# A change to a kernel

A Trainium2 kernel in raw Bass. Each change is traced through the code before it is run; then its result is given, and at the end why.

## The inputs

From the reference program:

~~~python
D_MODEL = 2048
BATCH = 1
SEQ = 256
DEPTH = 1
CHUNK = 64
PLE_DIM = 256
EPS = 1e-6
ATT_HEAD_DIM = 64
ATT_WIDTH = D_MODEL // 2
ATT_HEADS = ATT_WIDTH // ATT_HEAD_DIM
BAND_CHUNKS = 9
MAX_REL_DIST = 256
GLA_HEADS = 4
GLA_WIDTH = D_MODEL // 2
GLA_DV = GLA_WIDTH // GLA_HEADS
GLA_KEY_WIDTH = GLA_WIDTH // 2
GLA_DK = GLA_KEY_WIDTH // GLA_HEADS
GLA_GATE_RANK = 16
GLA_GATE_TAU = 16.0
MIX_WIDTH = ATT_WIDTH + GLA_WIDTH
IN_SPLITS = (ATT_WIDTH, ATT_WIDTH, ATT_WIDTH,
             GLA_KEY_WIDTH, GLA_KEY_WIDTH,
             GLA_WIDTH, GLA_WIDTH,
             GLA_GATE_RANK)
IN_PROJ_WIDTH = sum(IN_SPLITS)
D_FF = 5632
CONV_WIDTH = 3
HEAD_DIM = 64
A_Q_HEADS = 16
A_KV_HEADS = 4
A_GROUP = A_Q_HEADS // A_KV_HEADS
WINDOW = 128
B_HEADS = 16
BLOCK = 128
D_FF_2 = ((8 * D_MODEL // 3 + 255) // 256) * 256
A_Q_W = A_Q_HEADS * HEAD_DIM
A_KV_W = A_KV_HEADS * HEAD_DIM
B_W = B_HEADS * HEAD_DIM
IN_WIDTH = sum(IN_SPLITS_2)
_drawn_inputs = setup_inputs
def setup_inputs(seed=0):
    out = dict(first_inputs(seed))
    for name, value in second_inputs(seed + 1).items():
        if name != "x":
            out[name + "_2"] = value
    return out
def setup_inputs(seed=0):
    import zlib
    import numpy as np
    out = dict(_drawn_inputs(seed))
    spreads = {}
    factors = {'b_ffn_conv': 3.537,
     'norm_ple_w': 6.219,
     'norm_mix_g_2': 5.25,
     'sink_logits_2': 34.841,
     'norm_ffn_g_2': 4.071,
     'norm_final_g_2': 7.633}
    for name, (base, spread) in spreads.items():
        noise = np.random.default_rng([zlib.crc32(name.encode()), seed]).standard_normal(out[name].shape)
        drawn = base * np.exp(spread * noise) if base else spread * noise
        out[name] = __import__('jax').numpy.asarray(drawn.astype(out[name].dtype))
    for name, factor in factors.items():
        out[name] = (out[name] * factor).astype(out[name].dtype)
    return out
~~~

## The kernel

This version passes the check below. Parts that the changes do not touch are left out, as marked.

~~~python
from collections import namedtuple
from contextlib import ExitStack
import concourse.bass as bass
from concourse import mybir
F32 = mybir.dt.float32
F32R = mybir.dt.float32r
ACT = mybir.ActivationFunctionType
ALU = mybir.AluOpType
AXX = mybir.AxisListType.X
P = 128
T = 256
TB = T // P
D = 2048
KT = D // P
# ... lines 15 to 19 left out
HEADS = 16
PAIRS = HEADS // 2
# ... lines 22 to 25 left out
GLA_DV = 256
# ... lines 27 to 38 left out
FKT = FF // P
# ... lines 40 to 46 left out
C_OUT1 = C_IN1 + GATE1 // NT * 8
C_UP1 = C_OUT1 + D // NT * 8
C_DOWN1 = C_UP1 + 2 * FF // NT * 8
C_PROJ = C_DOWN1
C_PLE = C_PROJ + D // NT
C_IN2 = C_PLE + D // NT * 8
C_BR = C_IN2 + 8704 // NT * 8
C_OUT2 = C_BR + D // NT * 8
C_UP2 = C_OUT2 + D // NT * 8
# ... lines 56 to 68 left out
G_Y1 = G_X1 + 8
G_F1 = G_Y1 + 4
G_P = G_F1 + 8
G_PLE = G_P + 1
G_X2 = G_PLE + 8
G_M2 = G_X2 + 8
G_F2 = G_M2 + 8
X_PLE, X_NORM = 0, 4
N_IN1, N_F1, N_PLE, N_END1, N_IN2, N_F2, N_END2 = range(7)
# ... lines 78 to 95 left out
def landed(n):
    return sum(2 if m < C_OUT1 and (m - C_IN1) // 8 in QK_TILES else 1 for m in range(n % RING, n + 1, RING))
# ... lines 98 to 103 left out
Quad = namedtuple("Quad", "n half step j seven entry loads reused slots emptied rounded summed split opens ends")
def quads(stages, slots, between):
    made, loads = [], [0] * ENTRIES
    multiplied, rounded, summed, split = DOWN1[:4]
    for first_half, orders, at_end in stages:
        if made:
            multiplied, rounded, summed, split = [n + more for n, more in zip((multiplied, rounded, summed, split), between)]
        filled, at, behind = [0] * slots, FIRST_SLOT, [0] * ENTRIES
        for half, order in enumerate(orders):
            sevens = [i for i, (_, seven) in enumerate(order) if seven]
            for i, (j, seven) in enumerate(order):
# ... lines 115 to 131 left out
                made.append(Quad(len(made), first_half + half, i, j, seven, e, loads[e], behind[e], places, emptied,
                                 rounded, summed, split, i == group[0], i == group[-1]))
                behind[e] = split + 1
# ... lines 135 to 141 left out
    sevens, eights = iter(sevens), iter(eights)
# ... lines 143 to 180 left out
OUT_SEVENS, PLE_SEVENS = 2, 2
OUT_MERGES, PLE_MERGES = 8, 8
OUT1 = Counts(0, 0, 0, 0, 0, 0)
DOWN1 = behind_counts(OUT1, OUT_SEVENS, OUT_MERGES)
ACT_STEPS = 10
SLOTS, FIRST_SLOT, ENTRIES = 15, 4, 3
# ... lines 187 to 191 left out
UP_BETWEEN = [sum(n) for n in zip(out_counts(PLE_SEVENS), out_counts(OUT_SEVENS), UP_COUNTS)]
QUADS = quads(((0, ORDERS[0], True), (2, ORDERS[1], False)), SLOTS, UP_BETWEEN)
QUADS1, QUADS2 = QUADS[:2 * PER_HALF], QUADS[2 * PER_HALF:]
LAST = QUADS1[-1]
PLE = Counts(multiplied_by(LAST.n), LAST.rounded + 1, LAST.summed, LAST.split + 1, DOWN1.copied + 2, DOWN1.merged + 16)
OUT2 = behind_counts(PLE, PLE_SEVENS, PLE_MERGES)
UP_USED, UP_ROUNDED, UP_SUMMED, UP_SPLIT, UP_COPIED, UP_MERGED = behind_counts(OUT2, OUT_SEVENS, OUT_MERGES)
# ... lines 199 to 208 left out
def two_blocks_kernel(nc, x, p, norm_mix_w, w_in, rel_bias, w_gate_up, b_gate, gla_norm_w, w_out, norm_ffn_w,
# ... lines 210 to 212 left out
    with ctx:
# ... lines 214 to 236 left out
        A = sb("A", [P, KT, 2, T], F32R)
        AH, AL = A[:, :, 0, :], A[:, :, 1, :]
# ... lines 239 to 249 left out
        base = place[0] + (-place[0]) % 512
# ... lines 251 to 285 left out
        gnw = sb("gnw", [P, GLA_DV // P], at=o2 + 32000)
        QT1 = sb("QT1", [P, PAIRS, T], at=o1)
        KT1 = sb("KT1", [P, PAIRS, T], at=o2)
# ... lines 289 to 295 left out
        ZH = sb("ZH", [P, KT, T], F32R, at=o1)
        ZL = sb("ZL", [P, KT, T], F32R, at=o2)
# ... lines 298 to 310 left out
        SR = sb("SR", [P, 2, 7 * P], at=tail)
# ... lines 312 to 328 left out
        ASH = sb("ASH", [P, 2, 4 * P], F32R, at=base + (FKT + 32) * T * 4)
        ASL = sb("ASL", [P, 2, 4 * P], F32R, at=base + 32 * T * 4)
        ASF = sb("ASF", [P, 2, 4 * P], at=base + 32 * T * 4)
# ... lines 332 to 343 left out
        buffers1 = out_buffers("out1", OUT_SEVENS, base + 8192, (base + 28672, o2 + 16384), base + 16384, o2 + 24576, base)
        buffers_ple = out_buffers("ple", PLE_SEVENS, base + 28672, (free2, free2 + 8192), free2 + 16384, free2 + 22528,
                                  free2 + 28672)
        ple_gate = sb("ple_gate", [P, TB, NT], at=o3 + 4096)
        buffers2 = out_buffers("out2", OUT_SEVENS, free2, (base + (FKT + 36) * T * 4, free2 + TB * 2 * D * 4), tail,
# ... lines 349 to 362 left out
        QT2 = sb("QT2", [P, PAIRS, T], at=stationary + 16384)
# ... lines 364 to 375 left out
        QK3 = sb("QK3", [P, PAIRS, 2, T], at=stationary + 16384)
# ... lines 377 to 388 left out
        MH = sb("MH", [P, KT, T], F32R, at=base)
        ML = sb("ML", [P, KT, T], F32R, at=base + 16384)
# ... lines 391 to 398 left out
        turned, turned_hi, turned_lo = sem("turned"), sem("turned_hi"), sem("turned_lo")
# ... lines 400 to 430 left out
        o_full, o_hi, o_lo = sem("o_full"), sem("o_hi"), sem("o_lo")
# ... lines 432 to 450 left out
        q_hi, q_sum, q_lo, q_used = sem("q_hi"), sem("q_sum"), sem("q_lo"), sem("q_used")
# ... lines 452 to 457 left out
        def gain(w, kt):
            return gnw[:, kt % 2:kt % 2 + 1] if w is gnw else nw[:, w, kt:kt + 1]
# ... lines 460 to 499 left out
        def _(sp):
# ... lines 501 to 552 left out
            out_weights(w_out, C_OUT1, OUT1, OUT_SEVENS)
# ... lines 554 to 578 left out
            for q in QUADS1:
# ... lines 580 to 585 left out
                if q.half == 1 and q.step == 12:
# ... lines 587 to 595 left out
            out_weights(w_ple_gate, C_PLE, PLE, PLE_SEVENS)
# ... lines 597 to 600 left out
            out_weights(w_out2, C_OUT2, OUT2, OUT_SEVENS)
# ... lines 602 to 712 left out
        def _(pe):
            def chunk(H, L, kt, base, j, a, first, last, it=None, per=0, into=acc):
# ... lines 715 to 717 left out
                for k in range(CHUNK_KT):
                    if n < 2:
                        pe.wait_ge(*((first_lo, n + 1), (lo_done, n + 1))[k])
                    if n == 0:
                        pe.wait_ge(*((first_xlo, 1), (turned_lo, 1))[k])
                    for tb in range(TB):
# ... lines 724 to 726 left out
                        pe.matmul(o, H[:, kt + k, cols], WH[:, s, k], start=begin, stop=False)
                        pe.matmul(o, H[:, kt + k, cols], WL[:, s, k], start=False, stop=False)
                        mm = pe.matmul(o, L[:, kt + k, cols], WH[:, s, k], start=False, stop=end)
                mm.then_inc(chunk_used, 1)
            def tile(H, L, nk, base, j0, a, count, it=None, per=0, each=1, kt0=0, between=None, groups=None, into=acc):
                if into is acc:
                    pe.wait_ge(acc_free[a], count if it is None else count + each * it)
                for q in range(nk // CHUNK_KT):
                    if groups is not None and base + j0 + q:
                        pe.wait_ge(turned_lo, groups + kt0 // 2 + q + 1)
                    chunk(H, L, kt0 + CHUNK_KT * q, base, j0 + q, a, q == 0, q == nk // CHUNK_KT - 1, it, per, into)
                    if between is not None:
                        between(q)
            def turn(src, group, gs, ready=None, every=False):
                for g in gs:
# ... lines 742 to 746 left out
                    if n >= 4:
                        pe.wait_ge(turned_lo, n - 3)
# ... lines 749 to 760 left out
            def turned_tile(src, group, H, L, nk, base, a, count, ready=None, ahead=False, also=None):
# ... lines 762 to 770 left out
                tile(H, L, nk, base, 0, a, count, groups=group, between=rest)
            def out_seven(H, L, n, j, k, sevens, closes, o, buffers, free):
                cols, first, last = [slice(tb * P, (tb + 1) * P) for tb in range(TB)], k == 0, k == sevens - 1
                wh, wl, sh, sl = four(WH, n), four(WL, n), buffers.high, buffers.low[k % 2]
# ... lines 775 to 778 left out
                def raw(into, kt, tb, h, l, begin, end):
                    return product(into, H[:, kt, cols[tb]], L[:, kt, cols[tb]], h, l, begin, end)
                def summed(into, m, h, l, begin, end):
                    at = slice(m * P, (m + 1) * P)
                    return product(into, buffers.ah[:, j, at], buffers.al[:, j, at], h, l, begin, end)
# ... lines 784 to 797 left out
            def out_tiles(src, group, H, L, base, count, ready, o, sevens, buffers, banks_read, after):
                order, places = out_order(sevens), out_places(sevens)
                last = [max(i for i, (r, j) in enumerate(order) if r == role and j >= sevens) for role in range(2)]
                turned_tile(src, group, H, L, KT, base, 0, pair(count, 0), ready, True)
                pe.wait_ge(acc_free[1], pair(count, 1))
                for i, (role, j) in enumerate(order):
                    if i in places:
                        out_seven(H, L, base + 8 + i, j, places.index(i), sevens, i == places[-1] and i > last[0], o, buffers,
                                  pair(count, 0) + 1)
                    elif i - 1 not in places:
                        chunk(H, L, 2 * j, base + 8, i, 1 - role, i == 0,
                              (i == last[role] and (role or i > places[-1]), i == last[role]))
                def behind(q):
                    if q == 0:
                        pe.wait_ge(merged, o.merged + banks_read)
                    after(q)
                tile(H, L, KT, base, 24, 1, pair(count, 1) + 1, between=behind)
# ... lines 815 to 870 left out
            tile(AH, AL, KT, C_IN1, 0, 0, A_IN1, groups=G_X1, between=turn_next)
# ... lines 872 to 968 left out
            def band_slot(s):
# ... lines 970 to 973 left out
                if p is not None:
                    if p >= 2:
                        pe.wait_ge(o_lo, p - 1)
# ... lines 977 to 998 left out
            for n in range(1, GATE1 // NT):
                tile(AH, AL, KT, C_IN1 + 8 * n, 0, n % 2, A_IN1 + n // 2,
                     between=lambda q: in1_slot(8 * n + q))
            pe.wait_ge(o_lo, PAIRS)
            out_tiles(y1_cols, G_Y1 - 4, ZH, ZL, C_OUT1, A_OUT1, lambda n: (yg_done, n - 1), OUT1, OUT_SEVENS,
                      buffers1, 8, turn_ahead(x_cols, G_F1, slices_of(A_OUT1), 2, 6))
# ... lines 1005 to 1034 left out
            def last_groups(q):
                if q == 1:
                    turn(x_cols, G_F1, [6, 7], slices_of(A_OUT1))
                if q < 3:
                    pe.wait_ge(turned_lo, G_F1 + 2 * q + 4)
# ... lines 1040 to 1045 left out
            pe.wait_ge(turned_lo, G_F1 + 2)
# ... lines 1047 to 1092 left out
            def free_banks(q):
                if q.half % 2 and q.step == 0:
# ... lines 1095 to 1122 left out
            def projected(n):
# ... lines 1124 to 1128 left out
                pe.wait_ge(turned_lo, G_P + 1)
# ... lines 1130 to 1137 left out
            for n in range(D // NT):
                turn(x_cols, G_PLE, [n], whole_slices(0))
                projected(n)
            out_tiles(x_cols, G_PLE, AH, AL, C_PLE, A_PLE, whole_slices(0), PLE, PLE_SEVENS, buffers_ple, 5,
# ... lines 1142 to 1145 left out
            def turn_window(q):
                if q >= 4:
                    pe.wait_ge((qk_copied, qk_copied_v)[q % 2], PAIRS // 2 + (q - 4) // 2 + 1)
                if q < 4:
                    turn_four(PAIRS + q, lambda b, tb: PQ[:, tb, QA2 + (2 * q + b) * P:QA2 + (2 * q + b + 1) * P], q)
                else:
                    pe.wait_ge(kd_done, 7)
                    turn_four(PAIRS + q,
# ... lines 1154 to 1156 left out
            def window_slot(s):
# ... lines 1158 to 1160 left out
                if p is not None:
                    turn_weights(p, PAIRS + p, PB2, 1)
                p = pair_at(WINDOW_SLOTS, s)
                if p is not None:
                    if p == 0:
                        pe.wait_ge(qk_copied, PAIRS // 2 + 3)
                        pe.wait_ge(qk_copied_v, PAIRS // 2 + 3)
                    if p >= 2:
                        pe.wait_ge(o_lo, PAIRS + p - 1)
                    scores(p, PAIRS + p, QT2, KT2, lambda h: h // GROUP)
# ... lines 1171 to 1175 left out
                if q >= 0:
                    if q in (0, 2):
                        pe.wait_ge(o_lo, 2 * PAIRS - 1 + q // 2)
                    if q >= 4:
                        pe.wait_ge((qk_copied, qk_copied_v)[q % 2], PAIRS // 2 + 3 + (q - 4) // 2 + 1)
                    turn_four(PAIRS + 6 + q,
# ... lines 1182 to 1202 left out
            def stick_slot(s):
# ... lines 1204 to 1207 left out
                if p is not None:
                    pe.wait_ge((qk_copied, qk_copied_v)[p % 2], PAIRS // 2 + 3 + p // 2 + 1)
                    if p >= 2:
                        pe.wait_ge(o_lo, 2 * PAIRS + p - 1)
                    elif p == 0:
                        pe.wait_ge(qk_copied, PAIRS // 2 + 7)
                        pe.wait_ge(qk_copied_v, PAIRS // 2 + 7)
# ... lines 1215 to 1226 left out
            pe.wait_ge(o_lo, 3 * PAIRS)
            tile(AH, AL, KT // 2, C_BR, 0, 0, A_BR[0], into=tp)
            tile(AH, AL, KT // 2, C_BR, 4, 1, A_BR[1], kt0=KT // 2)
            with pe.Fori(1, D // NT - 1) as i:
                tile(AH, AL, KT // 2, C_BR, 0, 0, A_BR[0], i, 8)
                tile(AH, AL, KT // 2, C_BR, 4, 1, A_BR[1], i, 8, kt0=KT // 2)
# ... lines 1233 to 1237 left out
            tile(AH, AL, KT // 2, C_BR + 8 * n, 0, 0, A_BR[0] + n)
            tile(AH, AL, KT // 2, C_BR + 8 * n, 4, 1, A_BR[1] + n, kt0=KT // 2,
                 between=turn_ahead(m_cols, G_M2, slices_merged, 0))
            out_tiles(m_cols, G_M2, MH, ML, C_OUT2, A_OUT2, slices_merged, OUT2, OUT_SEVENS, buffers2, 8,
                      turn_ahead(x_cols, G_F2, slices_of(A_OUT2), 2))
# ... lines 1243 to 1256 left out
            turned_tile(x_cols, G_F2, AH, AL, KT, C_UP2, 0, A_UP2[0], slices_of(A_OUT2), ahead=True)
            tile(AH, AL, KT, C_UP2, 8, 1, A_UP2[1])
            def gate_up_seven(it, i, j, k, opens, ends, closes):
# ... lines 1260 to 1265 left out
                def raw(o, kt, tb, h, l, begin, end):
                    return product(o, AH[:, kt, cols[tb]], AL[:, kt, cols[tb]], h, l, begin, end)
# ... lines 1268 to 1285 left out
            def with_sevens(it):
# ... lines 1287 to 1289 left out
                for i, (a, j) in enumerate(order):
# ... lines 1291 to 1294 left out
                    elif i - 1 not in places:
                        chunk(AH, AL, 2 * j, C_UP2 + 16 * it, i, a, i == 0,
                              (i == last[a] and (a or i > places[-1]), i == last[a]))
                    turn_last(i)
            for it in range(1, FF // NT):
                if UP_SEVENS[it]:
                    with_sevens(it)
                else:
                    tile(AH, AL, KT, C_UP2 + 16 * it, 0, 0, A_UP2[0] + it, between=turn_h(it - 1, it == 1))
                    tile(AH, AL, KT, C_UP2 + 16 * it, 8, 1, A_UP2[1] + it)
# ... lines 1305 to 1307 left out
            for q in QUADS2[:-2]:
                free_banks(q)
                if q.half == 2 and q.step == 2:
# ... lines 1311 to 1314 left out
                else:
                    eight(q, turn_h(FF // NT - 1, False) if q.half == 2 and q.step == 0 else None)
# ... lines 1317 to 1326 left out
        def _(act):
# ... lines 1328 to 1338 left out
            def turn(H, group, gs, w=None):
                for g in gs:
                    n = group + g
                    act.wait_ge(turned, n + 1)
                    if w is None:
                        last = act.activation(H[:, 2 * g:2 * g + 2, :].rearrange("p a t -> p (a t)"), tp[:, n % 4, :],
                                              ACT.Copy)
                    else:
                        for k in range(2):
                            last = act.activation(H[:, 2 * g + k, :], tp[:, n % 4, k * T:(k + 1) * T], ACT.Copy,
                                                  scale=gain(w, 2 * g + k))
                    last.then_inc(turned_hi, 1)
            def squares(ready, norm, slices=range(4), junk=junk):
                for n in slices:
                    act.wait_ge(*ready(n))
                    if norm == 0 and n == 0:
                        act.wait_ge(sums_clear, 1)
                    if norm and n == 0:
                        act.wait_ge(sums, norm)
                    for tb in range(TB):
                        k = 8 * norm + 2 * n + tb
# ... lines 1360 to 1363 left out
            def sqrt_of(norm):
                act.wait_ge(mean, norm + 1)
                act.activation(sroot[:], smean[:], ACT.Sqrt).then_inc(root, 1)
            def hi_and_turn(base, j0, H, group, gs, w=None):
                for g in gs:
                    hi(base, [j0 + g - gs[0]])
                    turn(H, group, [g], w)
            def start(base, H, group, w, ready, norm, done=0):
                for n in range(4):
                    hi_and_turn(base, 4 + n, H, group, [4 + n], w)
                    if n >= done:
                        squares(ready, norm, [n])
                if done:
                    hi(base, [8])
                sqrt_of(norm)
# ... lines 1379 to 1383 left out
            def out_sums(base, k, o, buffers, between=None):
# ... lines 1385 to 1389 left out
                for m in range(2):
                    act.wait_ge(q_sum, o.summed + OUT_SUMS + 3 * k + 1 + 2 * m)
                    act.activation(buffers.high[:, 2 * m:2 * m + 2], buffers.sums[k % 2][:, 2 * m:2 * m + 2],
                                   ACT.Copy).then_inc(q_hi, 1)
            def out_chunks(base, o, sevens, buffers, behind_first=None, behind_pair=None):
                hi(base, [8])
                act.wait_ge(q_sum, o.summed + OUT_SUMS)
                act.activation(buffers.ah[:], buffers.af[:], ACT.Copy).then_inc(q_hi, 1)
                hi(base, [9])
                out_sums(base, 0, o, buffers, behind_first)
                hi(base, range(12, 14))
                out_sums(base, 1, o, buffers)
# ... lines 1402 to 1406 left out
                else:
                    out_sums(base, 2, o, buffers)
                    hi(base, range(20, 24))
                act.wait_ge(q_used, o.used + sevens)
                act.activation(buffers.p1[:, 0, :], tp[:, 0, :], ACT.Copy).then_inc(p1_copied, 1)
# ... lines 1412 to 1459 left out
            def out_hi(H, kt, p, g):
                act.wait_ge(o_full, g + 1)
                act.activation(H[:, kt, :], tp[:, banks(p)[0], 0:T], ACT.Copy).then_inc(o_hi, 1)
# ... lines 1463 to 1541 left out
            def band_slot(s):
# ... lines 1543 to 1549 left out
                if p is not None:
                    out_hi(ZH, p, p, p)
# ... lines 1552 to 1565 left out
            hi_and_turn(C_OUT1, 4, ZH, G_Y1 - 4, range(4, 8), gnw)
            out_chunks(C_OUT1, OUT1, OUT_SEVENS, buffers1, behind_pair=lambda: squares(slices_of(A_OUT1), N_F1, [0]))
            hi(C_OUT1, range(24, 28))
            squares(slices_of(A_OUT1), N_F1, [1])
            hi(C_OUT1, range(28, 30))
            hi_and_turn(C_OUT1, 30, AH, G_F1, range(5), 1)
            squares(slices_of(A_OUT1), N_F1, [2])
            hi_and_turn(C_OUT1, 35, AH, G_F1, [5], 1)
            hi(C_UP1, [4])
            turn(AH, G_F1, [6, 7], 1)
# ... lines 1576 to 1658 left out
            for q in QUADS1[3:]:
                roundings(q)
                if q.step == PER_HALF - 2:
                    copy_p1(q.half)
                if q.half == 1 and q.step in (13, 15):
                    n = (q.step - 13) // 2
# ... lines 1665 to 1669 left out
            turn(AH, G_PLE, [0], 2)
            act.wait_ge(q_used, multiplied_by(QUADS1[-1].n))
            hi(C_PROJ, [3])
            turn(AH, G_PLE, [1], 2)
            for n in range(D // NT):
# ... lines 1675 to 1678 left out
                if n < 2:
                    turn(AH, G_PLE, [2 + n], 2)
                hi(C_PROJ, [4 + n])
            start(C_PLE, AH, G_PLE, 2, whole_slices(0), N_PLE)
            def gate(a, it, first=False):
                act.wait_ge(inv_ready, N_PLE + 1)
                act.wait_ge(chunk_used, C_PLE + 8 * (a + 1) + 16 * it)
                if not first:
                    act.wait_ge(x_scaled, X_PLE + 2 * it + a)
                for tb in range(TB):
                    last = act.activation(GT[:, tb, :], acc[:, a, tb, :], ACT.Sigmoid, scale=inv[:, N_PLE, tb:tb + 1])
                last.then_inc(acc_free[a], 1)
            def gate_of_pair(role):
                act.wait_ge(merged, PLE.merged + (5, 7)[role])
                if role:
                    act.wait_ge(acc_free[0], A_PLE + 2)
                whole = (ple_gate, buffers_ple.p1)[role]
                for tb in range(TB):
                    last = act.activation(whole[:, tb, :], whole[:, tb, :], ACT.Sigmoid, scale=inv[:, N_PLE, tb:tb + 1])
                last.then_inc(merged, 1)
            out_chunks(C_PLE, PLE, PLE_SEVENS, buffers_ple, behind_first=lambda: gate(0, 0, first=True))
            gate_of_pair(0)
            hi(C_PLE, range(24, 28))
            gate_of_pair(1)
            for n in range(3):
                hi(C_PLE, [28 + n])
                if n < 2:
                    squares(slices_scaled(X_PLE), N_END1, [n])
            hi_and_turn(C_PLE, 31, XH, G_X2, range(4), 3)
            gate(1, 1)
            hi(C_PLE, [35])
# ... lines 1710 to 1717 left out
            def copy_window(q):
                m = PAIRS + q
# ... lines 1720 to 1727 left out
            for s in range(8 * (S_TILE - W_TILE)):
# ... lines 1729 to 1732 left out
                if p is not None:
                    copy_weights(p, PAIRS + p, PT2)
                p = pair_at(WINDOW_SLOTS, s - WEIGH)
                if p is not None:
                    out_hi(AH, p, p, PAIRS + p)
# ... lines 1738 to 1742 left out
                if q >= 0:
                    copy_pair(QT3, KT3, PAIRS + 6 + q, q, q % 4)
            act.wait_ge(inv_both, 1)
            def gates(n):
                a = (S_TILE + n) % 2
                act.wait_ge(chunk_used, C_IN2 + 8 * (S_TILE + n + 1))
                if n == 4:
                    act.wait_ge(o_full, 2 * PAIRS)
# ... lines 1751 to 1756 left out
            act.wait_ge(qk_turned, 2 * PAIRS + 6)
# ... lines 1758 to 1762 left out
            for s in range(8 * (IN2_TILES - S_TILE)):
                hi(C_IN2, [8 * S_TILE + 4 + s])
                p = pair_at(STICK_SLOTS, s - TRIANGLE)
                if p is not None:
                    for h in (2 * p, 2 * p + 1):
                        act.wait_ge(arg_full, h + 1)
                        act.wait_ge(o_full, 2 * PAIRS + p)
                        act.activation(SA[:, h % 2, :], tp[:, banks(p)[h % 2], 0:3 * P], ACT.Exp).then_inc(a_done, 1)
                p = pair_at(STICK_SLOTS, s - STICK_WEIGH)
                if p is not None:
                    out_hi(AH, PAIRS + p, p, 2 * PAIRS + p)
# ... lines 1774 to 1792 left out
            hi_and_turn(C_BR, 32, MH, G_M2, range(4))
            hi_and_turn(C_OUT2, 4, MH, G_M2, range(4, 8))
            out_chunks(C_OUT2, OUT2, OUT_SEVENS, buffers2)
            hi(C_OUT2, range(24, 30))
            hi_and_turn(C_OUT2, 30, AH, G_F2, range(4), 4)
            hi(C_OUT2, range(34, 36))
            start(C_UP2, AH, G_F2, 4, slices_of(A_OUT2), N_F2)
# ... lines 1800 to 1827 left out
            def up2(it, split, sums=0):
                base, places = C_UP2 + 16 * it, sevens_of(it)
                copy_at, silu_at = ((None, 11), (9, 13), (13, 15), (17, 18))[UP_SEVENS[it]]
                for i in range(8, 20):
# ... lines 1832 to 1840 left out
                    if it == 0 and i in (13, 17):
                        high, whole = ((ASH, ASF), (ASH2, ASF2))[i // 17]
                        act.wait_ge(q_sum, UP_SUMMED + (5, 10)[i // 17])
                        act.activation(high[:], whole[:], ACT.Copy).then_inc(q_hi, 1)
# ... lines 1845 to 1870 left out
            for q in QUADS2[2:]:
                roundings(q)
                if q.step == PER_HALF - 2:
                    copy_p1(q.half)
                if q.half == 3 and q.step in (3, 5):
                    squares(whole_slices(8), N_END2, [q.step // 2 - 1], junk2)
# ... lines 1877 to 1894 left out
        def _(dve):
            def lo(base, js, it=None, per=0):
                for j in js:
                    n = base + j
                    if n >= C_DOWN2:
                        continue
                    at = n if it is None else n + per * it
                    dve.wait_ge(hi_done, at + 1)
                    dve.tensor_tensor(WL[:, n % RING], WR[:, n % RING], WH[:, n % RING].bitcast(F32),
                                      ALU.subtract).then_inc(lo_done, 1)
            def turn(H, L, group, gs, w=None):
                for g in gs:
                    n = group + g
                    dve.wait_ge(turned_hi, n + 1)
                    if w is None:
                        last = dve.tensor_tensor(L[:, 2 * g:2 * g + 2, :].rearrange("p a t -> p (a t)"), tp[:, n % 4, :],
                                                 H[:, 2 * g:2 * g + 2, :].bitcast(F32).rearrange("p a t -> p (a t)"),
                                                 ALU.subtract)
                    else:
                        for k in range(2):
                            last = dve.scalar_tensor_tensor(
                                L[:, 2 * g + k, :], tp[:, n % 4, k * T:(k + 1) * T], gain(w, 2 * g + k),
                                H[:, 2 * g + k, :].bitcast(F32), ALU.mult, ALU.subtract)
                    last.then_inc(turned_lo, 1)
            def norm(n):
                dve.wait_ge(squared, 8 * (n + 1))
                dve.tensor_reduce(ssum[:], ss[:], AXX, ALU.add).then_inc(sums, 1)
                dve.wait_ge(sums, n + 1)
                dve.tensor_scalar(smean[:], ssum[:], 1.0 / D, EPS, ALU.mult, ALU.add).then_inc(mean, 1)
                dve.wait_ge(root, n + 1)
                dve.reciprocal(inv[:, n, :], sroot[:]).then_inc(inv_ready, 1)
                dve.wait_ge(inv_ready, n + 1)
# ... lines 1927 to 1932 left out
                dve.wait_ge(chunk_used, end + per * it)
                for tb in range(TB):
                    xs = X[:, tb, bass.ds(n * NT, NT)]
                    last = dve.tensor_tensor(xs, acc[:, a, tb, :], xs, ALU.add)
                last.then_inc(acc_free[a], 1)
            def lo_and_turn(base, j0, H, L, group, gs, w=None):
                for g in gs:
                    lo(base, [j0 + g - gs[0]])
                    turn(H, L, group, [g], w)
            def lo_pair(n):
# ... lines 1943 to 1962 stand in the diff
                if k > 1:
                    dve.wait_ge(q_used, o.used + k - 1)
                for m in (n, n + 1):
                    dve.wait_ge(w_loaded[m % RING], 16 * landed(m))
                dve.tensor_tensor(t[:, 0:2], r[:, 1:3], wide(r[:, 0:1], [P, 2, NT]), ALU.add).then_inc(q_sum, 1)
                dve.wait_ge(q_sum, at + 1)
# ... lines 1969 to 1976 stand in the diff
                                      buffers.high[:, 2 * m:2 * m + 2].bitcast(F32), ALU.subtract).then_inc(q_lo, 1)
            def out_merge(o, buffers, between):
                p1, q5, p7, p6 = [tp[:, k, :] for k in range(4)]
                x = [[X[:, tb, n * NT:(n + 1) * NT] for n in (1, 2)] for tb in range(TB)]
                g = buffers.p1[:, 0, :]
                dve.wait_ge(p1_copied, o.copied + 1)
                dve.tensor_tensor(g, p6, g, ALU.add).then_inc(merged, 1)
                dve.tensor_tensor(x[0][1], p1, x[0][1], ALU.add).then_inc(merged, 1)
                dve.tensor_tensor(x[0][0], q5, x[0][0], ALU.add).then_inc(merged, 1)
                dve.wait_ge(merged, o.merged + 3)
                dve.tensor_tensor(x[0][0], x[0][0], g, ALU.subtract).then_inc(merged, 1)
                between()
                dve.wait_ge(merged, o.merged + 4)
                dve.tensor_tensor(g, p7, g, ALU.add).then_inc(merged, 1)
                dve.tensor_tensor(x[1][0], q5, x[1][0], ALU.add).then_inc(merged, 1)
# ... lines 1992 to 2017 stand in the diff
                out_merge(o, buffers, lambda: lo(base, [23 if sevens == 3 else 20]))
                dve.wait_ge(merged, o.merged + 8)
                residual(1, 1, base + (20 if sevens == 3 else 18))
                lo(base, range(24 if sevens == 3 else 21, 28))
                residual(2, 0, base + 24)
                last()
                residual(3, 1, base + 32)
            dve.memset(neg_ones[:], -1.0).then_inc(ones_set, 1)
            dve.memset(smean[:], 0.0).then_inc(acc_free[0], 1)
            dve.memset(ss[:], 0.0).then_inc(sums_clear, 1)
# ... lines 2028 to 2033 left out
            dve.scalar_tensor_tensor(AL[:, 0, :], tp[:, 0, 0:T], gain(0, 0), AH[:, 0, :].bitcast(F32), ALU.mult,
                                     ALU.subtract).then_inc(first_xlo, 1)
            dve.wait_ge(turned_hi, 1)
            dve.scalar_tensor_tensor(AL[:, 1, :], tp[:, 2, 0:T], gain(0, 1), AH[:, 1, :].bitcast(F32), ALU.mult,
                                     ALU.subtract).then_inc(turned_lo, 1)
            dve.wait_ge(hi_done, 1)
            dve.tensor_tensor(WL[:, 0, 1], WR[:, 0, 1], WH[:, 0, 1].bitcast(F32), ALU.subtract).then_inc(lo_done, 1)
            turn(AH, AL, G_X1, [1], 0)
# ... lines 2042 to 2045 left out
            for n in range(2, 8):
                lo(C_IN1, [n])
                turn(AH, AL, G_X1, [n], 0)
            lo(C_IN1, [8])
            dve.wait_ge(vec_turned, 2)
            dve.tensor_copy(gnw[:], acc_bank(3)[:, 6 * KT:6 * KT + GLA_DV // P]).then_inc(gnw_in, 1)
# ... lines 2052 to 2056 left out
            norm(N_IN1)
# ... lines 2058 to 2073 left out
            def out_lo(H, L, kt, p, g):
                dve.wait_ge(o_hi, g + 1)
                dve.tensor_tensor(L[:, kt, :], tp[:, banks(p)[0], 0:T], H[:, kt, :].bitcast(F32),
                                  ALU.subtract).then_inc(o_lo, 1)
# ... lines 2078 to 2181 left out
            def band_slot(s):
# ... lines 2183 to 2197 left out
                if p is not None:
                    out_lo(ZH, ZL, p, p, p)
            for s in range(8, GATE1 // NT * 8):
                if s <= ROOT_SLOT + 1:
                    lo(C_IN1, [s + 4])
                    gla_slot(s)
                else:
                    band_slot(s)
                n = s // 8
                if s == 8:
                    scaled(to_p1(0), 0, C_IN1, 0, N_IN1)
                if s % 8 == 7 and n < R_TILES[0]:
                    scaled(to_p1(n), n % 2, C_IN1, n // 2, N_IN1)
                if s == SILU_SLOT + 1:
# ... lines 2212 to 2226 stand in the diff
            norm(N_F1)
            for tb in range(TB):
                last = dve.tensor_scalar(DG[:, tb, :], ident[:], inv[:, N_F1, tb:tb + 1], None, ALU.mult)
            last.then_inc(inv_spread, 1)
            dve.memset(ssum[:], 0.0).then_inc(h_lo, 1)
            lo(C_UP1, range(6, 8))
            def evac_u(a, half, it):
                dve.wait_ge(u_low, 4 * it + 2 * half + a + 1)
                dve.tensor_tensor(U[:, a], acc[:, a, :, 0:T], U[:, a], ALU.add).then_inc(acc_free[a], 1)
            def taps(a, half, it):
# ... lines 2237 to 2298 left out
            def start_sums(j):
                (a11, a21), (a12, a22) = [[CV[:, 0, k, tb * P:(tb + 1) * P] for tb in range(TB)] for k in range(2)]
# ... lines 2301 to 2304 left out
                dve.tensor_tensor(s1, a21, a22, ALU.subtract).then_inc(sums_made, 1)
                dve.tensor_tensor(s3, a11, a21, ALU.subtract).then_inc(sums_made, 1)
                dve.wait_ge(sums_made, 4 * j + 1)
                dve.tensor_tensor(s2, s1, a11, ALU.subtract).then_inc(sums_made, 1)
                dve.wait_ge(sums_made, 4 * j + 3)
                dve.tensor_tensor(s4, a12, s2, ALU.add).then_inc(sums_made, 1)
# ... lines 2311 to 2351 left out
            def behind(q):
                if q.half % 2 and q.step == 1:
                    dve.wait_ge(q_used, multiplied_by(q.n - 2))
                    add_plain(q.half - 1, 0)
                    add_plain(q.half - 1, 1)
                if q.step == PER_HALF - 2:
                    merge_first(q.half)
                elif q.step == PER_HALF - 1:
                    merge_second(q.half)
            for q in QUADS1[3:]:
                remainders(q)
                if q.half == 1 and q.step == PER_HALF - 3:
# ... lines 2364 to 2367 left out
                behind(q)
            turn(PTH, PTL, G_P, [0])
            dve.wait_ge(q_used, multiplied_by(QUADS1[-1].n) - 2)
            add_plain(1, 0)
            dve.wait_ge(q_used, multiplied_by(QUADS1[-1].n))
            add_plain(1, 1)
            turn(AH, AL, G_PLE, [0], 2)
            lo(C_PROJ, [2])
            turn(AH, AL, G_PLE, [1], 2)
            lo(C_PROJ, [3])
            for n in range(D // NT):
# ... lines 2379 to 2385 stand in the diff
                    dve.wait_ge(acc_free[n % 2], A_PLE + n // 2 + 1)
                else:
                    dve.wait_ge(merged, PLE.merged + (6, 8)[n - 1])
                cols = slice(n * NT, (n + 1) * NT)
                dve.tensor_tensor(whole[:], whole[:], PP[:, :, cols], ALU.mult).then_inc(g_mul, 1)
                dve.wait_ge(g_mul, n + 1)
                dve.tensor_tensor(X[:, :, cols], X[:, :, cols], whole[:], ALU.add).then_inc(x_scaled, 1)
            def merge_gate(between):
                n, (p1, g) = PLE.merged, [buffers_ple.p1[:, tb, :] for tb in range(TB)]
                q5, p7, p6 = [tp[:, k, :] for k in range(1, 4)]
                s0, s1 = [ple_gate[:, tb, :] for tb in range(TB)]
                dve.wait_ge(p1_copied, PLE.copied + 1)
                dve.tensor_tensor(g, p6, p1, ALU.add).then_inc(merged, 1)
                between()
                dve.wait_ge(chunk_used, C_PLE + (20 if PLE_SEVENS == 3 else 18))
                dve.wait_ge(merged, n + 1)
                dve.tensor_tensor(s0, acc[:, 1, 0, :], g, ALU.subtract).then_inc(merged, 1)
                dve.wait_ge(merged, n + 2)
                dve.tensor_tensor(g, p7, g, ALU.add).then_inc(merged, 1)
                dve.wait_ge(merged, n + 3)
                dve.tensor_tensor(s1, acc[:, 1, 1, :], g, ALU.subtract).then_inc(acc_free[1], 1)
                dve.tensor_tensor(s0, q5, s0, ALU.add).then_inc(merged, 1)
                dve.wait_ge(acc_free[1], A_PLE + 1)
                dve.tensor_tensor(s1, q5, s1, ALU.add).then_inc(merged, 1)
            def add_gate():
                dve.wait_ge(merged, PLE.merged + 6)
                dve.wait_ge(chunk_used, C_PLE + 24)
                for tb in range(TB):
# ... lines 2414 to 2422 stand in the diff
            lo(C_PLE, range(21, 23))
            gated(1, ple_gate)
            lo(C_PLE, range(23, 28))
            add_gate()
            gated(2, buffers_ple.p1)
            lo(C_PLE, range(28, 31))
            lo_and_turn(C_PLE, 31, XH, XL, G_X2, range(4), 3)
            gated(D // NT - 1)
            lo(C_PLE, [35])
            lo_and_turn(C_IN2, 4, XH, XL, G_X2, range(4, 8), 3)
            lo(C_IN2, [8])
            norm(N_END1)
# ... lines 2435 to 2443 left out
            norm(N_IN2)
# ... lines 2445 to 2473 left out
            def copy_window(q):
                m = PAIRS + q
# ... lines 2476 to 2485 left out
            for s in range(8 * (S_TILE - W_TILE)):
# ... lines 2487 to 2498 left out
                if p is not None:
                    out_lo(AH, AL, p, p, PAIRS + p)
                q = s - STICK_TURN
                if q >= 0:
                    copy_pair(QT3, KT3, PAIRS + 6 + q, q, q % 4)
# ... lines 2504 to 2513 left out
            for s in range(8 * (IN2_TILES - S_TILE)):
# ... lines 2515 to 2529 left out
                if p is not None:
                    out_lo(AH, AL, PAIRS + p, p, 2 * PAIRS + p)
# ... lines 2532 to 2537 left out
                dve.tensor_tensor(ga, acc[:, 0] if first is None else first, ga, ALU.mult).then_inc(acc_free[0], 1)
                second()
                dve.wait_ge(chunk_used, 8 * n + (C_BR + 8))
                dve.tensor_tensor(gb, acc[:, 1], gb, ALU.mult).then_inc(acc_free[1], 1)
                dve.wait_ge(acc_free[0], n + (A_BR[0] + 1))
                dve.wait_ge(acc_free[1], n + (A_BR[1] + 1))
                dve.tensor_tensor(ga, ga, gb, ALU.add).then_inc(m_ready, 1)
            merge(0, lambda: lo(C_BR, range(8, 12)), tp[:, 0:TB, :])
            with dve.Fori(1, D // NT - 1) as i:
                lo(C_BR, range(4, 8), i, 8)
# ... lines 2548 to 2556 stand in the diff
                dve.wait_ge(chunk_used, C_UP2 + 16 + 16 * it)
                if UP_SEVENS[it]:
                    dve.wait_ge(merged, UP_MERGED + merges_ahead(it) + 6)
                    for tb in range(TB):
                        dve.tensor_tensor(HB[:, tb, :], acc[:, 1, tb, :], HB[:, tb, :], ALU.add).then_inc(merged, 1)
                else:
                    dve.wait_ge(acc_free[0], A_UP2[0] + it + 1)
                for tb in range(TB):
                    if UP_SEVENS[it]:
                        dve.wait_ge(merged, UP_MERGED + merges_ahead(it) + 7 + tb)
                    up = HB[:, tb, :] if UP_SEVENS[it] else acc[:, 1, tb, :]
# ... lines 2568 to 2587 left out
            def sums_of_activations(whole, first, n):
                kts = slice(2 * first, 2 * first + 2 * whole.shape[1])
                dve.wait_ge(turned_lo, G_F2 + first + whole.shape[1])
                dve.tensor_tensor(whole[:].rearrange("p j (k t) -> p (j k) t", t=T), AH[:, kts, :].bitcast(F32),
                                  AL[:, kts, :].bitcast(F32), ALU.add).then_inc(q_sum, 1)
                a11, a21, a12, a22 = [whole[:, :, k * P:(k + 1) * P] for k in range(4)]
                dve.wait_ge(q_sum, UP_SUMMED + n + 1)
                dve.tensor_tensor(a22, a21, a22, ALU.subtract).then_inc(q_sum, 1)
                dve.wait_ge(q_sum, UP_SUMMED + n + 2)
                dve.tensor_tensor(a21, a11, a21, ALU.subtract).then_inc(q_sum, 1)
                dve.wait_ge(q_sum, UP_SUMMED + n + 3)
                dve.tensor_tensor(a11, a22, a11, ALU.subtract).then_inc(q_sum, 1)
                dve.wait_ge(q_sum, UP_SUMMED + n + 4)
                dve.tensor_tensor(a12, a12, a11, ALU.add).then_inc(q_sum, 1)
            def sums_of_blocks(n, k):
                r = four(WR, n)
                for m in (n, n + 1):
                    dve.wait_ge(w_loaded[m % RING], 16 * landed(m))
                if k:
                    dve.wait_ge(q_used, UP_USED + k)
                at = ACT_STEPS + 3 * k
                dve.tensor_tensor(USF[:, 0:2], r[:, 1:3], wide(r[:, 0:1], [P, 2, NT]), ALU.add).then_inc(q_sum, 1)
                dve.wait_ge(q_sum, UP_SUMMED + at + 1)
                dve.tensor_tensor(USF[:, 2], USF[:, 0], r[:, 2], ALU.add).then_inc(q_sum, 1)
                dve.wait_ge(q_sum, UP_SUMMED + at + 2)
                dve.tensor_tensor(USF[:, 3], USF[:, 2], r[:, 3], ALU.add).then_inc(q_sum, 1)
# ... lines 2614 to 2625 left out
            def make_sums(it, n):
                a11, a21, a12, a22 = [SR[:, 0:n, k * P:(k + 1) * P] for k in range(3, 7)]
                n = 4 * (SUM_J + it)
                dve.tensor_tensor(a22, a21, a22, ALU.subtract).then_inc(sums_made, 1)
                dve.wait_ge(sums_made, n + 1)
                dve.tensor_tensor(a21, a11, a21, ALU.subtract).then_inc(sums_made, 1)
                dve.wait_ge(sums_made, n + 2)
                dve.tensor_tensor(a11, a22, a11, ALU.subtract).then_inc(sums_made, 1)
                dve.wait_ge(sums_made, n + 3)
                dve.tensor_tensor(a12, a12, a11, ALU.add).then_inc(sums_made, 1)
            def up2(it, split, sums=0):
                base = C_UP2 + 16 * it
                places, sums_at = sevens_of(it), (None, 12, 13, 16)[UP_SEVENS[it]]
# ... lines 2639 to 2646 stand in the diff
                            gated_h(it)
                        split([i])
                    if i == sums_at:
                        gate_sums(it)
                    if it == 0 and i in (11, 15):
                        sums_of_activations((ASF, ASF2)[i // 15], (0, 2)[i // 15], (0, 5)[i // 15])
                    if it == 0 and i in (14, 18):
                        high, low, whole = ((ASH, ASL, ASF), (ASH2, ASL2, ASF2))[i // 18]
                        dve.wait_ge(q_hi, UP_ROUNDED + (1, 2)[i // 18])
                        dve.tensor_tensor(low[:], whole[:], high[:].bitcast(F32), ALU.subtract).then_inc(q_lo, 1)
                if UP_SEVENS[it] < 3:
                    gated_h(it)
                if UP_SEVENS[it + 1]:
                    k = sevens_ahead(it + 1)
                    sums_of_blocks(base + 20, k)
                    lo_pair(base + 20)
# ... lines 2663 to 2691 left out
            for q in QUADS2[2:]:
                remainders(q)
                behind(q)
                if q.half == 3 and q.step in (11, 13):
                    weight((q.step - 11) // 2)
# ... lines 2697 to 2748 left out
~~~

## The check

Each version is built for the chip and then run in the instruction-level simulator with its race detector on. The run must end, and the outputs must be finite and agree with the reference within bounds. A version can fail by a data race, a semaphore race, a deadlock, NaN or inf, wrong values, a read of memory that it has not written, or a refusal by the build. The simulator fills memory that was never written with NaN and refuses most reads of bytes that still belong to an earlier tile.

## Change 1, to the kernel above

~~~diff
--- before.py
+++ after.py
@@ -1943,20 +1943,23 @@
                 dve.wait_ge(hi_done, n + 2)
                 dve.tensor_tensor(four(WL, n)[:, 1:], four(WR, n)[:, 1:], four(WH, n)[:, 1:].bitcast(F32),
                                   ALU.subtract).then_inc(lo_done, 2)
-            def out_activations(H, L, o, buffers):
+            def out_activations(step, H, L, o, buffers):
                 whole, n = buffers.af, o.summed
                 kts = slice(0, 2 * whole.shape[1])
-                dve.tensor_tensor(whole[:].rearrange("p j (k t) -> p (j k) t", t=T), H[:, kts, :].bitcast(F32),
-                                  L[:, kts, :].bitcast(F32), ALU.add).then_inc(q_sum, 1)
                 a11, a21, a12, a22 = [whole[:, :, k * P:(k + 1) * P] for k in range(4)]
-                dve.wait_ge(q_sum, n + 1)
-                dve.tensor_tensor(a22, a21, a22, ALU.subtract).then_inc(q_sum, 1)
-                dve.wait_ge(q_sum, n + 2)
-                dve.tensor_tensor(a21, a11, a21, ALU.subtract).then_inc(q_sum, 1)
-                dve.wait_ge(q_sum, n + 3)
-                dve.tensor_tensor(a11, a22, a11, ALU.subtract).then_inc(q_sum, 1)
-                dve.wait_ge(q_sum, n + 4)
-                dve.tensor_tensor(a12, a12, a11, ALU.add).then_inc(q_sum, 1)
+                if step == 0:
+                    dve.tensor_tensor(whole[:].rearrange("p j (k t) -> p (j k) t", t=T), H[:, kts, :].bitcast(F32),
+                                      L[:, kts, :].bitcast(F32), ALU.add).then_inc(q_sum, 1)
+                elif step == 1:
+                    dve.wait_ge(q_sum, n + 1)
+                    dve.tensor_tensor(a22, a21, a22, ALU.subtract).then_inc(q_sum, 1)
+                    dve.wait_ge(q_sum, n + 2)
+                    dve.tensor_tensor(a21, a11, a21, ALU.subtract).then_inc(q_sum, 1)
+                elif step == 2:
+                    dve.wait_ge(q_sum, n + 3)
+                    dve.tensor_tensor(a11, a22, a11, ALU.subtract).then_inc(q_sum, 1)
+                    dve.wait_ge(q_sum, n + 4)
+                    dve.tensor_tensor(a12, a12, a11, ALU.add).then_inc(q_sum, 1)
             def out_blocks(base, k, o, buffers):
                 n, t, at = base + 8 + (2, 6, 10)[k], buffers.sums[k % 2], o.summed + OUT_SUMS + 3 * k
                 r = four(WR, n)
@@ -1969,8 +1972,7 @@
                 dve.tensor_tensor(t[:, 2], t[:, 0], r[:, 2], ALU.add).then_inc(q_sum, 1)
                 dve.wait_ge(q_sum, at + 2)
                 dve.tensor_tensor(t[:, 3], t[:, 2], r[:, 3], ALU.add).then_inc(q_sum, 1)
-            def out_low(base, k, o, buffers):
-                lo_pair(base + 8 + (2, 6, 10)[k])
+            def out_low(k, o, buffers):
                 for m in range(2):
                     dve.wait_ge(q_hi, o.rounded + 2 * k + m + 2)
                     dve.tensor_tensor(buffers.low[k % 2][:, 2 * m:2 * m + 2], buffers.sums[k % 2][:, 2 * m:2 * m + 2],
@@ -1992,26 +1994,31 @@
                 dve.wait_ge(merged, o.merged + 6)
                 dve.tensor_tensor(x[1][1], g, x[1][1], ALU.add).then_inc(merged, 1)
                 dve.tensor_tensor(x[1][0], x[1][0], g, ALU.subtract).then_inc(merged, 1)
-            def out_first(base, H, L, o, buffers):
-                out_activations(H, L, o, buffers)
-                lo(base, range(8, 10))
+            def out_first(base, H, L, o, buffers, turn_rest):
+                for g in range(4, 8):
+                    out_activations(g - 4, H, L, o, buffers)
+                    turn_rest(g)
+                out_blocks(base, 0, o, buffers)
+                lo(base, [8])
                 dve.wait_ge(q_hi, o.rounded + 1)
                 dve.tensor_tensor(buffers.al[:], buffers.af[:], buffers.ah[:].bitcast(F32), ALU.subtract).then_inc(q_lo, 1)
-                out_blocks(base, 0, o, buffers)
+                lo(base, [9])
             def out_rest(base, sevens, o, buffers):
-                lo(base, range(12, 14))
                 out_blocks(base, 1, o, buffers)
-                out_low(base, 1, o, buffers)
+                lo_pair(base + 14)
+                out_low(1, o, buffers)
                 lo(base, range(16, 18))
                 if sevens == 3:
                     out_blocks(base, 2, o, buffers)
-                    out_low(base, 2, o, buffers)
+                    lo_pair(base + 18)
+                    out_low(2, o, buffers)
                 else:
                     lo(base, range(18, 20))
-            def out_residuals(base, H, L, sevens, o, buffers, last):
-                out_first(base, H, L, o, buffers)
+            def out_residuals(base, sevens, o, buffers, last):
+                lo_pair(base + 10)
                 residual(0, 0, base + 8)
-                out_low(base, 0, o, buffers)
+                out_low(0, o, buffers)
+                lo(base, range(12, 14))
                 out_rest(base, sevens, o, buffers)
                 if sevens == 3:
                     lo(base, range(20, 23))
@@ -2212,15 +2219,16 @@
                     yg(R_TILES[0])
             yg(R_TILES[1])
             dve.wait_ge(gnw_in, 1)
-            lo_and_turn(C_OUT1, 4, ZH, ZL, G_Y1 - 4, range(4, 8), gnw)
+            dve.wait_ge(o_lo, PAIRS)
+            out_first(C_OUT1, ZH, ZL, OUT1, buffers1,
+                      lambda g: lo_and_turn(C_OUT1, g, ZH, ZL, G_Y1 - 4, [g], gnw))
             def last_lo(base, group, w, ahead=4):
                 def go():
                     lo(base, range(28, 30))
                     lo_and_turn(base, 30, AH, AL, group, range(ahead), w)
                     lo(base, range(30 + ahead, 36))
                 return go
-            dve.wait_ge(o_lo, PAIRS)
-            out_residuals(C_OUT1, ZH, ZL, OUT_SEVENS, OUT1, buffers1, last_lo(C_OUT1, G_F1, 1, 6))
+            out_residuals(C_OUT1, OUT_SEVENS, OUT1, buffers1, last_lo(C_OUT1, G_F1, 1, 6))
             lo(C_UP1, [4])
             turn(AH, AL, G_F1, [6, 7], 1)
             lo(C_UP1, [5])
@@ -2379,7 +2387,8 @@
                 if n < 2:
                     turn(AH, AL, G_PLE, [2 + n], 2)
                 lo(C_PROJ, [4 + n])
-            lo_and_turn(C_PLE, 4, AH, AL, G_PLE, range(4, 8), 2)
+            dve.wait_ge(turned_lo, G_PLE + PLE_SEVENS)
+            out_first(C_PLE, AH, AL, PLE, buffers_ple, lambda g: lo_and_turn(C_PLE, g, AH, AL, G_PLE, [g], 2))
             norm(N_PLE)
             def gated(n, whole=GT):
                 if n in (0, 3):
@@ -2414,9 +2423,9 @@
                     whole = buffers_ple.p1[:, tb, :]
                     last = dve.tensor_tensor(whole, acc[:, 0, tb, :], whole, ALU.add)
                     last.then_inc(*((acc_free[0], 1) if tb else (merged, 1)))
-            dve.wait_ge(turned_lo, G_PLE + PLE_SEVENS)
-            out_first(C_PLE, AH, AL, PLE, buffers_ple)
-            out_low(C_PLE, 0, PLE, buffers_ple)
+            lo_pair(C_PLE + 10)
+            out_low(0, PLE, buffers_ple)
+            lo(C_PLE, range(12, 14))
             gated(0)
             out_rest(C_PLE, PLE_SEVENS, PLE, buffers_ple)
             merge_gate(lambda: lo(C_PLE, [20]))
@@ -2548,9 +2557,9 @@
                 merge(i, lambda: lo(C_BR, range(8, 12), i, 8))
             lo(C_BR, range(28, 32))
             merge(D // NT - 1, lambda: lo_and_turn(C_BR, 32, MH, ML, G_M2, range(4)))
-            lo_and_turn(C_OUT2, 4, MH, ML, G_M2, range(4, 8))
             dve.wait_ge(turned_lo, G_M2 + OUT_SEVENS)
-            out_residuals(C_OUT2, MH, ML, OUT_SEVENS, OUT2, buffers2, last_lo(C_OUT2, G_F2, 4))
+            out_first(C_OUT2, MH, ML, OUT2, buffers2, lambda g: lo_and_turn(C_OUT2, g, MH, ML, G_M2, [g]))
+            out_residuals(C_OUT2, OUT_SEVENS, OUT2, buffers2, last_lo(C_OUT2, G_F2, 4))
             lo_and_turn(C_UP2, 4, AH, AL, G_F2, range(4, 8), 4)
             norm(N_F2)
             def gated_h(it):
@@ -2639,8 +2648,8 @@
                 for i in range(8, 20):
                     if i in places:
                         k = sevens_ahead(it) + places.index(i)
+                        sums_of_blocks(base + i, k)
                         lo_pair(base + i)
-                        sums_of_blocks(base + i, k)
                         lo_sums(k)
                     elif i - 1 not in places:
                         if i == 18 and UP_SEVENS[it] == 3:
~~~

### Trace

**Step 1. The diff, hunk by hunk.**
- `out_activations(step, ...)`: the five DVE instructions on `buffers.af` are split over steps 0, 1 and 2. Semaphore `q_sum`.
- `out_low(k, o, buffers)`: loses its leading `lo_pair` (WL, `lo_done`, `hi_done`).
- `out_first(..., turn_rest)`: now runs the turns of groups 4 to 7 between the steps, then `out_blocks(0)`, `lo` 8, the `al` subtraction, `lo` 9. `out_rest` now calls `lo_pair` itself, and `out_residuals` calls `lo_pair` and `lo` 12, 13.
- OUT1 call: `wait_ge(o_lo, PAIRS)` moves ahead of the turns.
- PLE: `out_first` moves from after `norm(N_PLE)` and the `gated`/`add_gate` definitions to before `norm(N_PLE)`. `lo_pair`, `out_low` and `lo` 12, 13 stay after it.
- OUT2: `out_first` takes over the turns; the `turned_lo` wait comes first.
- `up2`: `sums_of_blocks` and `lo_pair` are swapped.

**Step 2. Counts in the split `out_activations`.** Step 0 increments `q_sum` once, step 1 twice, step 2 twice, step 3 (g = 7) not at all: 5 in total, as before. Steps 1 and 2 wait on n+1, n+2, n+3, n+4, each before the instruction that needs it. ACT waits for `o.summed + OUT_SUMS` before rounding `buffers.af`. The up projection's matching constants (`UP_SUMMED + (5, 10)`) agree with 5 per group of sums. Nothing is lost in the split.

**Step 3. Arguments of `lo_and_turn(C_OUT1, g, ZH, ZL, G_Y1 - 4, [g], gnw)`.** Inside, `lo(base, [j0 + g - gs[0]])` gives `lo(C_OUT1, [g])` for g = 4, 5, 6, 7, then `turn` of the same group. These are the old four pairs in the old order. `lo_done` therefore still rises chunk by chunk.

**Step 4. Order of `lo_done` after 7.** Old: 8, 9, 10–11, 12, 13, 14–15, 16... New: 8 and 9 in `out_first`, `lo_pair(base + 10)`, `lo(base, range(12, 14))`, then `lo_pair(base + 14)` after `out_blocks(1)`. The sequence of WL writes is unchanged, and each `out_blocks` still reads its WR slots before that pair's `lo_pair`.

**Step 5. The OUT1 operands.** Does step 0 read ZH, ZL groups that are written? It reads kts 0 to 3 (two sevens, `slice(0, 4)`): `out_lo(ZH, ZL, p, p, p)` wrote the ZL part, after waiting on `o_hi` for the ZH part that ACT's `out_hi` wrote; `wait_ge(o_lo, PAIRS)` now stands before `out_first`. That wait is fed by earlier instructions of the same DVE queue, so it is not circular. Whether `af` overlaps the source of `y1_cols`, which PE may still be transposing, depends on `out_buffers` and on lines left out; no finding there.

**Step 6. OUT1 against ACT.** DVE needs `hi_done` for 4 to 7 and `turned_hi`, from ACT's `hi_and_turn(C_OUT1, 4, ZH, G_Y1 - 4, range(4, 8), gnw)`. ACT then runs `out_chunks`: `hi(base, [8])`, wait `q_sum`, round `af` into `ah`, `hi(base, [9])`. DVE has already issued all five sums, `out_blocks(0)` waits only for the weights, then `lo` 8 needs `hi` 8, `al` needs `q_hi`, and `lo` 9 needs `hi` 9. The two queues match here. No square root stands between the turns and `out_chunks` on ACT.

**Step 7. PLE against ACT.** Is there such an interposed item here? ACT runs `start(C_PLE, AH, G_PLE, 2, whole_slices(0), N_PLE)`: for n = 0..3, `hi_and_turn(base, 4 + n, ...)` and `squares`. `done` is 0, so the `if done: hi(base, [8])` line is skipped. Then `sqrt_of(N_PLE)`: `act.wait_ge(mean, norm + 1)`, that is `mean` ≥ 3 with N_PLE = 2. Only after it does ACT reach `out_chunks(C_PLE, ...)`, whose first line is `hi(base, [8])`.

DVE now runs, in order: `wait_ge(turned_lo, G_PLE + 2)`, the turns 4 to 7 with the sums, `out_blocks(C_PLE, 0, ...)`, `lo(base, [8])`. That last one executes `dve.wait_ge(hi_done, at + 1)` with at = C_PLE + 8, so it needs `hi_done` ≥ C_PLE + 9.

What has ACT rounded by then? `hi(C_PROJ, [4 + n])` reaches C_PROJ + 7 = C_PLE + 3, since C_PLE = C_PROJ + D // NT = C_PROJ + 4. `start` adds C_PLE + 4 to C_PLE + 7. So `hi_done` stops at C_PLE + 8, one short.

**Step 8. Can `mean` reach 3 some other way?** The printed increment is in DVE `norm(n)`: `dve.tensor_scalar(smean[:], ...).then_inc(mean, 1)`, once per norm. `norm(N_IN1)` and `norm(N_F1)` give 2. The third is `norm(N_PLE)`, which in the new order comes after `out_first` on the same queue. DVE waits for ACT's chunk 8, and ACT waits for DVE's mean: a cycle. Even past `lo` 8, `wait_ge(q_hi, o.rounded + 1)` would hit the same wall, since that increment is also in `out_chunks`. In the old order `norm(N_PLE)` preceded `out_first`, so ACT was released first. The waits are fixed in queue order, so no schedule avoids this.

**Step 9. The remaining places.** OUT2: ACT runs `hi_and_turn(C_OUT2, 4, ...)` then `out_chunks` with no square root between; `start(C_UP2, ...)` comes later, and DVE's `norm(N_F2)` follows its last `lo_and_turn` as before. `up2`: `sums_of_blocks` waits for weights and `q_used` of earlier sevens, neither needing the present pair's `lo_done`, so the swap adds no cycle.

**Step 10. Weighing.** The PLE cycle is certain on every schedule. A possible overlap of `af` or `sums[0]` with bytes still in use cannot be settled from the printed lines and is at most possible. OUT1 is expected to get through, and the run is expected to stop in the PLE part with DVE on `hi_done` and ACT on `mean`: a deadlock.

Verdict before the run: it deadlocks (chance of passing: 3 in 100).

### Result

The version deadlocked.

~~~text
DeadlockException: Deadlock detected!
simulate(): machine quiescent with 51 timeline(s) still parked — deadlock:
  core 0 I-14941: parked on SemWait { wait: SyncWait { sync_type: semaphore, id: 123, ant_name: Some("mean"), wait_mode: sem_ge_imm, wait_value: Some(3), wait_reg: None }, receive_overhead_ns: 8 }
  core 0 I-19077: parked on SemWait { wait: SyncWait { sync_type: semaphore, id: 104, ant_name: Some("hi_done"), wait_mode: sem_ge_imm, wait_value: Some(317), wait_reg: None }, receive_overhead_ns: 7 }
  core 0 I-2165: parked on SemWait { wait: SyncWait { sync_type: semaphore, id: 107, ant_name: Some("acc_free0"), wait_mode: sem_ge_imm, wait_value: Some(37), wait_reg: None }, receive_overhead_ns: 35 }
[cut]
~~~

## Trying a fix

Steps 7 and 8 found it: `mean` at 3 is `sqrt_of(N_PLE)` on ACT; `hi_done` at 317 is `C_PLE + 9`, DVE's `lo(base, [8])` inside `out_first`. The repair runs `norm(N_PLE)` after turn 7, before that wait. Step 9 clears OUT2. The message is cut.

~~~diff
--- before.py
+++ after.py
@@ -2389,6 +2389,9 @@
                 lo(C_PROJ, [4 + n])
             dve.wait_ge(turned_lo, G_PLE + PLE_SEVENS)
-            out_first(C_PLE, AH, AL, PLE, buffers_ple, lambda g: lo_and_turn(C_PLE, g, AH, AL, G_PLE, [g], 2))
-            norm(N_PLE)
+            def turn_ple(g):
+                lo_and_turn(C_PLE, g, AH, AL, G_PLE, [g], 2)
+                if g == 7:
+                    norm(N_PLE)
+            out_first(C_PLE, AH, AL, PLE, buffers_ple, turn_ple)
             def gated(n, whole=GT):
                 if n in (0, 3):
~~~

After turn 7, ACT needs nothing more from DVE before its last squares, so `norm` gets `squared`, raises `mean`, and ACT passes to `hi(base, [8])`. No count changes. The sums still start among the turns. The remaining risk is that `buffers_ple.af`, now written before the norm, lies on bytes that ACT's squares or PE's projection still use; its placement is left out. A hidden race of that kind there or in OUT2 weighs moderately. Chance of passing: 77 in 100.

The patched version passed the check.

The pass confirms that the PLE wait cycle is gone. The statement that ACT needs nothing more from DVE before its last squares rests on `whole_slices`, which is left out; the pass agrees with it. It also clears, in the simulator, the forecast's doubt about where `buffers_ple.af` lies; the patched version was not run on a chip. The patch cures the fault and keeps the sums among the turns. It gives up running block sums 0 ahead of `norm(N_PLE)`. Another place would be Activation, with chunk 8, the `af` rounding and chunk 9 ahead of `sqrt_of(N_PLE)`. Chunk 9 must move too, because `out_first` ends with `lo(base, [9])`. That version was not run, and the slot waits inside `hi` are left out.

## Why change 1 failed

The rule comes from the code: each queue takes its waits in order, so an increment queued behind a wait cannot help to release it. Before the change, `norm(N_PLE)` stood ahead of `out_first`, and that protected these lines. The waits are part of the program, so a chip would hang too; the Trainium skill's hang page names an unsatisfiable set of semaphore waits as a usual cause. No chip run was made.

The trace in hindsight. The forecast was right. Steps 7 and 8 decided it, and both hold. Step 2's count of 5 against `OUT_SUMS` rests on a value in left-out lines, and so does step 5's slice of 4. The doubt in step 5 about `af` overlapping bytes in use is eased, since the patched version keeps that OUT1 code unchanged; that covers the simulator only. The clearance of OUT2 and `up2` in step 9 agrees with that pass too.

To carry over. When waits are moved ahead of other work on one engine's queue, list what the other engines must do before they supply each awaited increment, and check that none of it needs an increment that now stands behind that wait.
